# A change to a kernel

A Trainium2 kernel in Tile for eight cores. Each change is traced through the code before it is run; then its result is given, and at the end why.

## The inputs

From the reference program:

~~~python
D_MODEL = 1024
BATCH = 1
SEQ = 256
DEPTH = 2
GRID_W = 64
N_MEM = 256
HEAD_DIM = 64
NORM_EPS = 1e-6
MEM_HEADS = 4
MEM_DIM = MEM_HEADS * HEAD_DIM
MIX_DIM = D_MODEL - MEM_DIM
NA_HEADS = MIX_DIM // HEAD_DIM
NA_WIN_H = 8
NA_WIN_W = 16
NA_QBLK_W = 16
NA_KBLK_W = NA_QBLK_W + NA_WIN_W
NA_IN = 3 * MIX_DIM + MEM_DIM
GLA_HEADS = 4
GLA_DK = MIX_DIM // 2 // GLA_HEADS
GLA_DV = MIX_DIM // GLA_HEADS
GLA_GATE_RANK = 16
GLA_TAU = 16.0
GLA_CHUNK = 64
GLA_IN = 2 * GLA_HEADS * GLA_DK + 2 * MIX_DIM + 2 * GLA_GATE_RANK + MEM_DIM
N_GROUPS = 4
EXPERTS_PER_GROUP = 8
N_EXPERTS = N_GROUPS * EXPERTS_PER_GROUP
TOP_K = 2
EXPERT_FF = 512
MOE_BLOCK = 256
N_NA_LAYERS = (DEPTH + 1) // 2
N_GLA_LAYERS = DEPTH // 2
kernel_name = "hybrid_na_gla_hmoe_encoder"
_drawn_inputs = setup_float32
def setup_float32(seed: int = 0) -> dict:
    key = jax.random.key(0)
    ks = jax.random.split(key, 21)
    nrm = lambda k, shape, s: jax.random.normal(k, shape, jnp.float32) * s
    D = D_MODEL
    return {
        "x": nrm(ks[0], (BATCH, SEQ, D), 1.0),
        "mem": nrm(ks[1], (BATCH, N_MEM, D), 1.0),
        "mem_norm": 1.0 + nrm(ks[2], (D,), 0.02),
        "final_norm": 1.0 + nrm(ks[3], (D,), 0.02),
        "norm_mix": 1.0 + nrm(ks[4], (DEPTH, D), 0.02),
        "norm_ffn": 1.0 + nrm(ks[5], (DEPTH, D), 0.02),
        "w_mem_kv": nrm(ks[6], (DEPTH, D, 2 * MEM_DIM), D ** -0.5),
        "w_out": nrm(ks[7], (DEPTH, D, D), D ** -0.5),
        "na_w_in": nrm(ks[8], (N_NA_LAYERS, D, NA_IN), D ** -0.5),
        "na_rpb": nrm(ks[9], (N_NA_LAYERS, NA_HEADS, 2 * NA_WIN_H - 1, 2 * NA_WIN_W - 1), 0.1),
        "gla_w_in": nrm(ks[10], (N_GLA_LAYERS, D, GLA_IN), D ** -0.5),
        "gla_gate_up": nrm(ks[11], (N_GLA_LAYERS, 2, GLA_GATE_RANK, GLA_HEADS * GLA_DK), GLA_GATE_RANK ** -0.5),
        "gla_gate_bias": nrm(ks[12], (N_GLA_LAYERS, 2, GLA_HEADS * GLA_DK), 0.1),
        "gla_out_norm": 1.0 + nrm(ks[13], (N_GLA_LAYERS, GLA_DV), 0.02),
        "moe_w_group": nrm(ks[14], (DEPTH, D, N_GROUPS), D ** -0.5),
        "moe_b_group": nrm(ks[15], (DEPTH, N_GROUPS), 0.01),
        "moe_w_router": nrm(ks[16], (DEPTH, D, N_EXPERTS), D ** -0.5),
        "moe_b_router": nrm(ks[17], (DEPTH, N_EXPERTS), 0.01),
        "moe_w1": nrm(ks[18], (DEPTH, N_EXPERTS, D, EXPERT_FF), D ** -0.5),
        "moe_w3": nrm(ks[19], (DEPTH, N_EXPERTS, D, EXPERT_FF), D ** -0.5),
        "moe_w2": nrm(ks[20], (DEPTH, N_EXPERTS, EXPERT_FF, D), EXPERT_FF ** -0.5),
    }
def setup_float32(seed=0):
    import zlib
    import numpy as np
    out = dict(_drawn_inputs(seed))
    spreads = {}
    factors = {'mem_norm': 8.0,
     'final_norm': 27.043,
     'moe_b_group': 29.672,
     'na_rpb': 4.206,
     'gla_gate_up': 4.6,
     'gla_gate_bias': 8.0,
     'gla_out_norm': 31.44,
     'moe_b_router': 8.0,
     'norm_ffn': 2.672}
    for name, (base, spread) in spreads.items():
        noise = np.random.default_rng([zlib.crc32(name.encode()), seed]).standard_normal(out[name].shape)
        drawn = base * np.exp(spread * noise) if base else spread * noise
        out[name] = __import__('jax').numpy.asarray(drawn.astype(out[name].dtype))
    for name, factor in factors.items():
        out[name] = (out[name] * factor).astype(out[name].dtype)
    return out
def setup_inputs():
    return {k: jnp.asarray(v).astype(jnp.bfloat16) for k, v in setup_float32(0).items()}
~~~

## The kernel

This version passes the check below. Parts that the changes do not touch are left out, as marked.

~~~python
import numpy as np
from concourse import mybir
import concourse.bass as bass
A8 = ("core_a", "core_b", "hbm")
BF, F32, F16 = mybir.dt.bfloat16, mybir.dt.float32, mybir.dt.float16
AF = mybir.ActivationFunctionType
OP = mybir.AluOpType
X = mybir.AxisListType.X
G8 = [list(range(8))]
EPS = 1e-6
NEG = -30000.0
def input_shard_spec():
    return {
        "moe_w1": (None, A8, None, None),
        "moe_w3": (None, A8, None, None),
        "moe_w2": (None, A8, None, None),
        "w_out": (None, None, A8),
        "moe_w_group": (None, A8, None),
        "moe_w_router": (None, A8, None),
    }
def _consts():
    i = np.arange(128)
# ... lines 23 to 28 left out
    U = (i[:, None] < i[None, :]).astype(np.float32)
    iota = np.tile(np.arange(32, dtype=np.float32)[None, :] - 64.0, (128, 1))
    blk = (i[:, None] // 32 == np.arange(4)[None, :]).astype(np.float32)
    after = (c[None, :] >= i[:, None] % 64).astype(np.float32)
    before = (c[None, :] <= i[:, None] % 64).astype(np.float32)
# ... lines 34 to 37 left out
def kernel(tc, ins, outs):
    with tc.manual_schedule():
        _program(tc, ins, outs)
def _program(tc, ins, outs):
    nc = tc.nc
    V, S, P, T, SY = nc.vector, nc.scalar, nc.gpsimd, nc.tensor, nc.sync
    ET = mybir.EngineType
    ENGINES = [ET.PE, ET.Activation, ET.DVE, ET.SP, ET.Pool]
    SYNC = mybir.DependencyInfo(mybir.DependencyClass.Sync, mybir.DependencyReason.DATA)
# ... lines 47 to 49 left out
    with (
        tc.tile_pool(name="sb", bufs=1) as sb,
        tc.tile_pool(name="wt", bufs=4) as wt,
        tc.tile_pool(name="ps", bufs=8, space=bass.MemoryType.PSUM) as pp,
    ):
        def t(shape, dt, name, tag=None):
            return sb.tile(shape, dt, name=name, tag=tag or name)
        def ps(shape, dt, name):
            return pp.tile(shape, dt, name=name, tag="ps")
        wz = t([128, 512], BF, "wz")
        V.memset(wz[:], 0.0)
        def warm(n):
            w = ps([128, 512], F32, "w")
            for _ in range(n):
                T.matmul(w[:], wz[:, 0:128], wz[:], start=True, stop=True)
        xm = t([128, 2, 2, 1024], BF, "xm")
        x, mem = xm[:, 0], xm[:, 1]
        CA = t([128, 448], BF, "CA")
        CB = t([128, 292], BF, "CB")
# ... lines 69 to 72 left out
        S.dma_start(out=CA[:, 0:320], in_=dca[:, :])
# ... lines 74 to 121 left out
        after, before = CB[:, 164:228], CB[:, 228:292]
        onesb = t([128, 128], BF, "onesb")
        MU = t([128, 2, 256], BF, "MU")
        W1, W3, W2 = {}, {}, {}
        flight = []
        DEPTH = 4
        def wload(dst, src, after=None):
            d = SY.dma_start(out=dst, in_=src)
            if after is not None:
                tc.add_manual_dep(d.ins, after.ins.name, SYNC, reason="load behind the exchange")
            if len(flight) >= DEPTH:
                tc.add_manual_dep(d.ins, flight[-DEPTH].name, SYNC, reason="bounded weight loads in flight")
            flight.append(d.ins)
        def load_experts(l, after=None):
            for nm, D in (("w1", W1), ("w3", W3)):
                for e in range(4):
                    D[l, e] = wt.tile([128, 8, 512], BF, name=nm)
# ... lines 139 to 143 left out
            for e in range(4):
                W2[l, e] = wt.tile([128, 4, 1024], BF, name="w2")
# ... lines 146 to 162 left out
        def load_mixer_kv(after):
            wload(wl[:, :, 192:448], glw[:, :, bass.ds(hd * 192 + 768, 256)], after)
            wload(wl[:, :, 448:544], glw[:, :, bass.ds(pid * 96 + 1536, 96)])
            wload(wo1[:], w1o.rearrange("(p k) f -> p k f", k=8))
# ... lines 167 to 208 left out
        XH = t([128, 2, 8, 256], F16, "XH")
        XL = t([128, 2, 8, 256], F16, "XL")
        def rsqrt(dst, src, n):
            S.activation(dst, src, AF.Ln, bias=epst[:], scale=1.0 / n)
            S.activation(dst, dst, AF.Exp, scale=-0.5)
        def hilo(k2, a, g, hi, lo):
            xp = ps([128, 2, 256], F32, "xp")
            for kk in range(2):
                k = 2 * k2 + kk
                for i in range(2):
                    T.matmul(xp[:, kk, 128 * i:128 * i + 128], a[:, i, 128 * k:128 * k + 128], ident, start=True, stop=True)
            for kk in range(2):
                k = 2 * k2 + kk
                S.activation(hi[:, k], xp[:, kk], AF.Copy, scale=g[:, k:k + 1])
            for kk in range(2):
                k = 2 * k2 + kk
                V.scalar_tensor_tensor(lo[:, k], xp[:, kk], g[:, k:k + 1], hi[:, k], OP.mult, OP.subtract)
# ... lines 226 to 234 left out
        bias = t([128, 2, 2, 256], BF, "bias", "bias")
# ... lines 236 to 243 left out
        V.tensor_copy(rss[:], rs4[:, bass.ds(hi6v * 2, 2)])
        def own(a, k, c0, c1):
            return a[:, bass.ds(hi6t, 1), k, c0:c1].rearrange("p a f -> p (a f)")
        q_ps = ps([128, 256], F32, "q_ps")
        for k in range(8):
            T.matmul(q_ps[:], wq[:, k], XH[:, 0, k], start=(k == 0), stop=False)
            T.matmul(q_ps[:], wq[:, k], XL[:, 0, k], start=False, stop=(k == 7))
        k_ps = ps([128, 256], F32, "k_ps")
        for k in range(8):
            T.matmul(k_ps[:], wkk[:, k], own(XH, k, 0, 256), start=(k == 0), stop=False)
            T.matmul(k_ps[:], wkk[:, k], own(XL, k, 0, 256), start=False, stop=(k == 7))
        v_ps = [ps([128, 128], F32, "v_ps") for i in range(2)]
        def v_proj(i):
            for k in range(8):
                T.matmul(v_ps[i][:], own(XH, k, 128 * i, 128 * i + 128), wv[:, k], start=(k == 0), stop=False)
                T.matmul(v_ps[i][:], own(XL, k, 128 * i, 128 * i + 128), wv[:, k], start=False, stop=(k == 7))
        v_proj(0)
        def bcrow(cols, name):
            p = ps([128, 256], F32, name + "_ps")
            for i in range(2):
                T.matmul(p[:, 128 * i:128 * i + 128], cols[:, i:i + 1].to_broadcast([128, 128]), identf[:], start=True, stop=True)
            return p
        bcs_ps = bcrow(rss[:], "bcs")
        bcx_ps = bcrow(rsx, "bcx")
# ... lines 268 to 273 left out
        S.copy(bcs[:], bcs_ps[:])
        S.activation(bcx[:], bcx_ps[:], AF.Copy, scale=0.125)
        V.tensor_tensor(kT[:], k_ps[:], bcs[:], OP.mult)
        V.tensor_tensor(qT[:], q_ps[:], bcx[:], OP.mult)
# ... lines 278 to 280 left out
        for h in range(2):
            hh = slice(64 * h, 64 * h + 64)
            for qt in range(2):
                T.matmul(s_ps[h][:, qt], qT[hh, 128 * qt:128 * qt + 128], kT[hh, :], start=True, stop=False)
                T.matmul(s_ps[h][:, qt], Js[:], bias[:, h, qt], start=False, stop=True)
        v_proj(1)
        nm = [t([128, 2], F32, f"nm{h}") for h in range(2)]
        sm = [t([128, 2], F32, f"sm{h}") for h in range(2)]
        pr_ = [t([128, 2, 256], F32, f"pr{h}") for h in range(2)]
        p16 = [t([128, 2, 256], F16, f"p16{h}") for h in range(2)]
        pt = [t([128, 2, 256], F16, f"pt{h}") for h in range(2)]
        for h in range(2):
            V.tensor_reduce(nm[h][:], s_ps[h][:], X, OP.max, negate=True)
        for h in range(2):
            for qt in range(2):
                S.activation(pr_[h][:, qt], s_ps[h][:, qt], AF.Exp, bias=nm[h][:, qt:qt + 1], accum_out=sm[h][:, qt:qt + 1])
            S.activation(v0[:, h], v_ps[h][:], AF.Copy, scale=rss[:, h:h + 1])
        def norm_transpose(h):
            V.reciprocal(sm[h][:], sm[h][:])
            for qt in range(2):
                V.tensor_scalar(p16[h][:, qt], pr_[h][:, qt], sm[h][:, qt:qt + 1], None, OP.mult)
            tp = [ps([128, 256], F16, "tp") for kt in range(2)]
            for kt in range(2):
                for qt in range(2):
                    T.transpose(tp[kt][:, 128 * qt:128 * qt + 128], p16[h][:, qt, 128 * kt:128 * kt + 128], ident16[:])
            S.copy(pt[h][:, 0], tp[0][:])
            V.tensor_copy(pt[h][:, 1], tp[1][:])
        o_ps = ps([128, 256], F32, "o_ps")
        def pv(h):
            hh = slice(64 * h, 64 * h + 64)
            for kt in range(2):
                T.matmul(o_ps[hh, :], v0[:, kt, hh], pt[h][:, kt], start=(kt == 0), stop=(kt == 1))
# ... lines 313 to 317 left out
        S.copy(att0[:], o_ps[:])
        class Exchange:
            def __init__(self, outs):
                self.cm = tc.collective(replica_groups=G8, shared_outs=outs, sems=len(outs))
                self.cc, self.n = self.cm.__enter__(), 0
            def send(self, *moves):
                incs = []
                for dst, src, kw in moves:
                    sem = self.cc.sems[self.n]
                    self.n += 1
                    incs.append((sem, self.cc.remote_dma_broadcast_einops(dst, src, remote_sem=sem, **kw), dst))
                for sem, inc, dst in incs:
                    self.cc.wait_inc(sem, inc, acquire=[dst])
            def close(self):
                self.cm.__exit__(None, None, None)
        GATHER = dict(repeat="R p f -> S p R f")
        SCATTER = dict(rearrange="R p S f -> S p R f")
        ROWS = dict(repeat="R (q k) f -> S (R q) k f", sizes={"k": 8})
        def mixer_exchange(l, att_all, parts):
            pall = t([128, 8, 26], F32, f"pall{l}", "Tpall")
            xall = t([128, 8, 256], F16, f"xall{l}", "sh")
            mall = t([128, 8, 10], BF, f"mall{l}", "Tmall")
            return Exchange([att_all[z] for z in parts] + [pall[:], xall[:], mall[:]]), pall, xall, mall
        att_all = t([128, 8, 256], F16, "att_all0", "XL")
        xc, pall, xall, mall = mixer_exchange(0, att_all, [slice(0, 128)])
        xc.send((att_all[:], att0[:], ROWS))
        xs = t([128, 2, 128], BF, "xs")
        V.tensor_copy(xs[:], x[:, :, bass.ds(pidv * 128, 128)])
# ... lines 346 to 350 left out
        for l in range(2):
            V.tensor_scalar(gwr[:, l], wrt[:, l], gslf[:, l:l + 1], None, OP.mult)
        def mixer_tail(l, xc, pall, xall, att_all, wo, res, resT, yrecv, maps):
            pT = ps([128, 256], F32, "pT")
            pN = ps([128, 2, 128], F32, "pN")
            if l == 0:
                for i in range(2):
                    T.matmul(pT[:, 128 * i:128 * i + 128], xs[:, i], ident, start=(i == 0), stop=False, skip_group_check=True)
                T.matmul(pN[:].rearrange("p a b -> p (a b)"), ident, xs[:].rearrange("p a b -> p (a b)"), start=True, stop=False, skip_group_check=True)
            else:
                T.matmul(pT[:], identf[:], resT[:], start=True, stop=False, skip_group_check=True)
                T.matmul(pN[:].rearrange("p a b -> p (a b)"), identf[:], res[:].rearrange("p a b -> p (a b)"), start=True, stop=False, skip_group_check=True)
                for i in range(2):
                    for r in range(8):
                        T.matmul(pN[:, i], maps[:, r, 128 * i:128 * i + 128], yrecv[:, r], start=False, stop=False, skip_group_check=True)
            if l == 0:
                warm(6)
            for c in range(8):
                T.matmul(pT[:], wo[:, c], att_all[:, c], start=False, stop=(c == 7), skip_group_check=True)
            x1T = t([128, 256], F32, f"x1T{l}", "x1T0")
            sq = t([128, 256], F32, f"sq{l}", "Tsq")
            S.copy(x1T[:], pT[:])
            S.activation(sq[:], pT[:], AF.Square)
            for i in range(2):
                for c in range(8):
                    T.matmul(pN[:, i], att_all[:, c, 128 * i:128 * i + 128], wo[:, c], start=False, stop=(c == 7), skip_group_check=True)
                if i == 0:
                    lp = ps([128, 2, 37], F32, "lp")
# ... lines 379 to 390 left out
            V.tensor_copy(x1[:], pN[:])
            xc.send((pall[:], pay[:].rearrange("p r j c -> p r (j c)"), SCATTER),
                    (xall[:], x1h[:].rearrange("p a b -> p (a b)"), GATHER))
            return x1, x1h, x1T
        def route(l, xc, pall, mall):
            lg = t([128, 2, 13], F32, f"lg{l}", "Tlg")
# ... lines 397 to 401 left out
            L = t([128, 2, 12], F32, f"L{l}", "TL")
# ... lines 403 to 424 left out
            V.tensor_tensor(ex[:, :, 8:12], gl, gmx[:].unsqueeze(2).to_broadcast([128, 2, 4]), OP.subtract)
            S.activation(ex[:], ex[:], AF.Exp)
            S.preload_act_table(AF.Silu)
            pm = pmx[l][:, 0:8].rearrange("p (i e) -> p i e", i=2)
            V.scalar_tensor_tensor(pm, mk[:], -64.0, pos[:, 0:2], OP.mult, OP.add)
            V.tensor_reduce(pmx[l][:, 8:9], pos[:, 2], X, OP.max)
            xc.send((mall[:], pmx[l][:], GATHER))
            xc.close()
            Sx = t([128, 2, 128], F16, f"Sx{l}", "TSx")
            for i in range(2):
                V.tensor_tensor(Sx[:, i].rearrange("p (e s) -> p e s", e=4), pm[:, i].unsqueeze(2).to_broadcast([128, 4, 32]),
                                iota.unsqueeze(1).to_broadcast([128, 4, 32]), OP.is_equal)
            V.tensor_tensor(msk[:], el, m8[:, :, 1:2].to_broadcast([128, 2, 8]), OP.is_ge)
            V.tensor_tensor(ex[:, :, 0:8], ex[:, :, 0:8], msk[:], OP.mult)
            den = t([128, 2, 2], F32, f"den{l}", "Tden")
            V.tensor_reduce(den[:, :, 0], ex[:, :, 0:8], X, OP.add)
            V.tensor_reduce(den[:, :, 1], ex[:, :, 8:12], X, OP.add)
            tot = t([128, 2], F32, f"tot{l}", "Ttot")
            V.tensor_tensor(tot[:], den[:, :, 0], den[:, :, 1], OP.mult)
            V.reciprocal(tot[:], tot[:])
            rg = t([128, 2, 5], F16, f"rg{l}", "Trg")
            V.tensor_copy(rg[:, :, 0], rst[:])
            V.tensor_tensor(rg[:, :, 1:5], ex[:, :, bass.ds((pidv % 2) * 4, 4)], tot[:].unsqueeze(2).to_broadcast([128, 2, 4]), OP.mult)
            pf = t([128, 2, 4], F32, f"pf{l}", "Tpf")
            V.scalar_tensor_tensor(pf[:], mk[:], -512.0, pos[:, 0:2], OP.mult, OP.add)
            return Sx, rg, pf
        def experts(l, Sx, rg, pf, mall, xall, behind, extra):
            xg = t([128, 8, 128], F16, f"xg{l}", "xl")
            ysb = t([128, 1024], F16, f"ysb{l}", "junk")
            ysx = t([128, 1024], F16, f"ysx{l}", "bias")
            a1 = t([128, 512], F32, f"a1{l}", "Ta1")
            a2 = t([128, 512], F16, f"a2{l}", "Ta2")
            aT = t([128, 4, 128], F16, f"aT{l}", "TaT")
            sv = t([128, 2], F32, f"sv{l}", "Tsv")
            gsel = t([128, 4], F32, f"gsel{l}", "Tgsel")
            wg = t([128, 256], F16, f"wg{l}", "pr1")
            over_xm = t([128, 2, 8, 2, 128], F16, f"over_xm{l}", "xm")
            ysend, yx = over_xm[:, 0], over_xm[:, 1]
            cg = t([128, 1], mybir.dt.int32, f"cg{l}", "Tcg")
            Sall = t([128, 2, 8, 128], F16, f"Sall{l}", "azmz")
            maps = t([128, 8, 256], F16, f"maps{l}", "Tmaps")
            def up(W):
                dst = ps([128, 512], F32, "h")
                for k in range(8):
                    for e in range(4):
                        es = slice(32 * e, 32 * e + 32)
                        T.matmul(dst[es, :], xg[:, k, es], W[l, e][:, k], start=(k == 0), stop=(k == 7), tile_position=(0, 32 * e))
                return dst
            def gather():
                gp = [ps([128, 4, 128], F32, "gp") for _ in range(2)]
                for k in range(8):
                    for i in range(2):
                        T.matmul(gp[k // 4][:, k % 4], xall[:, k, 128 * i:128 * i + 128], Sx[:, i], start=(i == 0), stop=(i == 1))
                V.tensor_tensor(xg[:, 0:4], gp[0][:], gffn[l][:, 0:4].unsqueeze(2).to_broadcast([128, 4, 128]), OP.mult)
                for k in range(4, 8):
                    S.activation(xg[:, k], gp[1][:, k - 4], AF.Copy, scale=gffn[l][:, k:k + 1])
                svp = ps([128, 5], F32, "svp")
                for i in range(2):
                    T.matmul(svp[:], Sx[:, i], rg[:, i], start=(i == 0), stop=(i == 1))
                V.tensor_copy(sv[:, 0:1], svp[:, 0:1])
                V.scalar_tensor_tensor(gsel[:], svp[:, 1:5], 1.0, blk, OP.mult, OP.mult, accum_out=sv[:, 1:2])
            def hidden(between=lambda: None):
                h1 = up(W1)
                S.activation(a1[:], h1[:], AF.Silu, scale=sv[:, 0:1])
                between()
                h3 = up(W3)
                for hh in range(2):
                    ap_ = ps([128, 2, 128], F16, "ap_")
                    c0 = slice(256 * hh, 256 * hh + 256)
                    V.scalar_tensor_tensor(a2[:, c0], h3[:, c0], sv[:, 0:1], a1[:, c0], OP.mult, OP.mult)
                    for f in (2 * hh, 2 * hh + 1):
                        T.transpose(ap_[:, f % 2], a2[:, 128 * f:128 * f + 128], ident16[:])
                    S.copy(aT[:, 2 * hh:2 * hh + 2], ap_[:])
                return [ps([128, 512], F32, "yy") for n in range(2)]
            def down(yy, c0, c1):
                n, o = c0 // 512, c0 % 512
                for f in range(4):
                    for e in range(4):
                        es = slice(32 * e, 32 * e + 32)
                        T.matmul(yy[n][es, o:o + c1 - c0], aT[:, f, es], W2[l, e][:, f, c0:c1], start=(f == 0), stop=(f == 3), tile_position=(0, 32 * e), skip_group_check=True)
            def gated(dst, yy, c0, c1):
                n, o = c0 // 512, c0 % 512
                return V.tensor_scalar(dst[:, c0:c1], yy[n][:, o:o + c1 - c0], sv[:, 1:2], None, OP.mult)
            reg = []
            def read_counts():
                V.tensor_reduce(cg[:], mall[:, :, 8], X, OP.max)
                reg.append(nc.values_load(cg[0:1, 0:1], engines=ENGINES, min_val=0, max_val=256,
                                          skip_runtime_bounds_check_because="a count of the 256 tokens"))
                for i in range(2):
                    V.tensor_tensor(Sall[:, i].rearrange("p r (e s) -> p r e s", e=4), mall[:, :, 4 * i:4 * i + 4].unsqueeze(3).to_broadcast([128, 8, 4, 32]),
                                    iota.unsqueeze(1).unsqueeze(1).to_broadcast([128, 8, 4, 32]), OP.is_equal)
            gather()
            yy = hidden(read_counts)
            down(yy, 0, 512)
            gated(ysb, yy, 0, 512)
            for r in range(0, 8, 2):
                mp = ps([128, 2, 256], F16, "mp")
                for u in range(2):
                    for i in range(2):
                        T.transpose(mp[:, u, 128 * i:128 * i + 128], Sall[:, i, r + u], ident16[:])
                S.copy(maps[:, r:r + 2], mp[:])
            for c0 in (512, 768):
                down(yy, c0, c0 + 256)
                last = gated(ysb, yy, c0, c0 + 256)
            S.preload_act_table_set("natural_log_exp_and_others")
            behind(last)
            over = reg[0]
            recv = t([128, 3104], F16, f"recv{l}", "XL")
            yrecv = recv[:, 0:1024].rearrange("p (r f) -> p r f", r=8)
            land = [recv[:, a:b].bitcast(F32).rearrange("p (r f) -> p r f", r=8) for a, b in (((1024, 3104),), ((1024, 2064), (2064, 3104)))[l]]
            ec = Exchange([yrecv, yx] + land)
            ec.send((yrecv, ysb[:].rearrange("p (s f) -> p s f", s=8), SCATTER))
            prm = t([128, 2, 4], F32, f"prm{l}", "Tprm")
            with tc.If(over > 32, preferred_fallthrough_block=False):
                V.memset(ysend, 0.0)
                V.tensor_scalar(prm[:], pf[:], 1.0, 448.0, OP.mult, OP.add)
                with tc.For_i(32, over, 32):
                    V.tensor_scalar(prm[:], prm[:], 1.0, -32.0, OP.mult, OP.add)
                    for i in range(2):
                        V.tensor_tensor(Sx[:, i].rearrange("p (e s) -> p e s", e=4), prm[:, i].unsqueeze(2).to_broadcast([128, 4, 32]),
                                        iota.unsqueeze(1).to_broadcast([128, 4, 32]), OP.is_equal)
                    gather()
                    wp = ps([128, 256], F16, "wp")
                    for i in range(2):
                        T.transpose(wp[:, 128 * i:128 * i + 128], Sx[:, i], ident16[:])
                    V.tensor_copy(wg[:], wp[:])
                    yy = hidden()
                    for n in range(2):
                        nn = slice(512 * n, 512 * n + 512)
                        down(yy, 512 * n, 512 * n + 512)
                        gated(ysx, yy, 512 * n, 512 * n + 512)
                        for i in range(2):
                            cp = ps([128, 512], F32, "cp")
                            T.matmul(cp[:], wg[:, 128 * i:128 * i + 128], ysx[:, nn], start=True, stop=True)
                            V.tensor_tensor(ysend[:, 4 * n:4 * n + 4, i], ysend[:, 4 * n:4 * n + 4, i], cp[:].rearrange("p (a b) -> p a b", a=4), OP.add)
                ec.send((yx, ysend, dict(rearrange="R p S i f -> S p R i f")))
                extra(yx)
                S.preload_act_table_set("natural_log_exp_and_others")
            ec.n = 2
            return yrecv, maps, ec, land
        def sum_natural(yx):
            p = ps([128, 2, 128], F32, "xn")
            for r in range(8):
                T.matmul(p[:].rearrange("p a b -> p (a b)"), ident16[:], yx[:, r].rearrange("p a b -> p (a b)"), start=(r == 0), stop=(r == 7))
            return p
        def extra0(yx):
            p = sum_natural(yx)
            V.tensor_tensor(x1[:], x1[:], p[:], OP.add)
            p = ps([128, 2, 128], F32, "xt")
            for i in range(2):
                for r in range(8):
                    T.matmul(p[:, i], yx[:, r, i], ident16[:], start=(r == 0), stop=(r == 7))
            V.tensor_tensor(x1T[:], x1T[:], p[:].rearrange("p a b -> p (a b)"), OP.add)
        def extra1(yx):
            p = sum_natural(yx)
            V.tensor_tensor(x3h[:], x3h[:], p[:], OP.add)
        x1, _, x1T = mixer_tail(0, xc, pall, xall, att_all, wo0, None, None, None, None)
        warm(12)
        rt = route(0, xc, pall, mall)
        yrecv, maps, ec, (hall,) = experts(0, *rt, mall, xall, load_mixer_kv, extra0)
        V.tensor_copy(gu[:], gub[:])
        x2T = t([128, 256], F32, "x2T", "qT")
# ... lines 587 to 590 left out
        for i in range(2):
            for r in range(8):
                T.matmul(yT[i][:], yrecv[:, r], maps[:, r, 128 * i:128 * i + 128], start=False, stop=(r == 7))
        pay2 = t([128, 130], F32, "pay2", "Tpay")
        sq2 = t([128, 256], F32, "sq2", "Tsq")
# ... lines 596 to 605 left out
        load_experts(1, gate)
        ec.send((hall, pay2[:], GATHER))
        ec.close()
        bcm_ps = bcrow(rsm, "bcm")
        S.copy(bcm[0:64], bcm_ps[0:64])
# ... lines 611 to 624 left out
        V.tensor_reduce(s1[:], hall[:, :, 128:130].rearrange("p r i -> p i r"), X, OP.add)
        rs1 = t([128, 2], F32, "rs1")
        rsqrt(rs1[:], s1[:], 1024)
        z_ps = [ps([128, 256], F32, "z_ps") for d in range(2)]
        for d in range(2):
# ... lines 630 to 634 left out
        rtok = t([128, 2, 2, 32], F16, "rtok")
        V.tensor_tensor(rtok[:, :, 0], r_ps[:], rs1[:].unsqueeze(2).to_broadcast([128, 2, 32]), OP.mult)
        for i in range(2):
            V.scalar_tensor_tensor(rtok[:, i, 1], r_ps[:, i], rs1[:, i:i + 1], rtok[:, i, 0], OP.mult, OP.subtract)
        nrs = t([128, 2], F32, "nrs")
        V.tensor_scalar(nrs[:], rs1[:], -1.0, None, OP.mult)
        rsq = t([128, 2], F32, "rsq")
        V.tensor_tensor(rsq[:], rs1[:], rs1[:], OP.mult)
        def projT(p, cols, m, k0=0, k1=8):
            for k in range(k0, k1):
                T.matmul(p[0:m], wl[:, k, cols:cols + m], hT[k], start=(k == 0), stop=(k == 7))
# ... lines 646 to 662 left out
        C = t([96, 514], F32, "C")
# ... lines 664 to 667 left out
        S.activation(az[:, 0], z_ps[0][0:96], AF.Abs)
        S.activation(az[:, 0], az[:, 0], AF.Exp, scale=-1.0)
        S.activation(az[:, 1], z_ps[1][0:96], AF.Abs)
        S.activation(az[:, 0], az[:, 0], AF.Ln, bias=1.0)
        S.activation(az[:, 1], az[:, 1], AF.Exp, scale=-1.0)
        S.activation(az[:, 1], az[:, 1], AF.Ln, bias=1.0)
        for d in range(2):
            V.tensor_scalar(mz[:, d], z_ps[d][0:96], 0.0, None, OP.min)
        gv_ps = ps([128, 2, 192], F32, "gv_ps")
        for i in range(2):
            for k in range(8):
                T.matmul(gv_ps[:, i], hT[k][:, 128 * i:128 * i + 128], wl[:, k, 192:384], start=(k == 0), stop=(k == 7))
        ms_ps = ps([128, 2, 256], F32, "ms_ps")
        gg_ps = ps([128, 2, 96], F32, "gg_ps")
        for i in range(2):
            for k in range(8):
                T.matmul(gg_ps[:, i], hT[k][:, 128 * i:128 * i + 128], wl[:, k, 448:544], start=(k == 0), stop=(k == 7))
        def cview(off, dims):
            a = C[:]
            return bass.AP(a.tensor, a.offset + off, [list(a.ap[0])] + [list(z) for z in dims])
        def c4(ap):
            return ap.rearrange("p (a b) -> p a b", b=64)
        nref = t([96, 2, 3], F32, "nref")
        D = t([96, 2, 256], F32, "D", "Tbig2")
        DK = t([96, 2, 192], F32, "DK", "Tbig3")
        EQ = t([96, 2, 256], F32, "EQ", "junk")
        EK = t([96, 2, 256], F32, "EK", "xl")
        st = t([96, 2, 384], F32, "st", "xm")
        v1 = t([128, 2, 192], F16, "v1")
        eg = t([128, 2, 96], F32, "eg")
        gg = t([128, 2, 96], F32, "gg")
        nm1 = t([128, 2], F32, "nm1")
        sm1 = t([128, 2], F32, "sm1")
        at = ps([128, 2, 256], F32, "at")
        db = ps([128, 2, 64], F32, "db")
        so_, sq_, sc_ = {}, {}, {}
        for J in range(3):
            so_[0, J] = (0, 192, 320)[J]
            sq_[0, J] = slice(64 * (J + 1), 256)
            sc_[0, J] = slice(1 + 64 * (J + 1), 257)
            so_[1, J] = (0, 64, 192)[J]
            sq_[1, J] = slice(0, 64 * (J + 1))
            sc_[1, J] = slice(257, 257 + 64 * (J + 1))
        def stv(d, J):
            w = sq_[d, J].stop - sq_[d, J].start
            return st[:, d, so_[d, J]:so_[d, J] + w]
        def half(ch):
            return slice(64 * (ch % 2), 64 * (ch % 2) + 64)
        def scan(d):
            base = 1 + 256 * d
            if d == 0:
                V.tensor_tensor_scan(C[:, 1:257], az[:, 0], mz[:, 0], 0.0, OP.add, OP.subtract)
            else:
                V.tensor_tensor_scan(C[:, 258:514], mz[:, 1], az[:, 1], 0.0, OP.add, OP.subtract)
            V.tensor_scalar(nref[:, d], cview(64 + 257 * d, [[64, 3]]), 1.0 / 16, None, OP.mult)
            V.tensor_tensor(c4(D[:, d]), cview(base, [[64, 4], [1, 64]]), cview(32 + 257 * d, [[64, 4], [0, 64]]), OP.subtract)
            V.tensor_tensor(c4(DK[:, d]), cview(1 + 320 * d, [[64, 3], [1, 64]]), cview(64 + 257 * d, [[64, 3], [0, 64]]), OP.subtract)
        def decay(d):
            for J in range(3):
                S.activation(stv(d, J), C[:, sc_[d, J]], AF.Exp, bias=nref[:, d, J:J + 1], scale=-1.0 / 16)
            S.activation(DK[:, d], DK[:, d], AF.Exp, scale=1.0 / 16)
            S.activation(EK[:, d], D[:, d], AF.Exp, scale=1.0 / 16)
            S.activation(EQ[:, d], D[:, d], AF.Exp, scale=-1.0 / 16)
        def keys(d):
            (P if d == 0 else V).tensor_tensor(DK[:, d], DK[:, d], k1[:, 0:192] if d == 0 else k1[:, 64:256], OP.mult)
            P.tensor_tensor(EK[:, d], EK[:, d], k1[:], OP.mult)
        def queries(d):
            for J in range(3):
                V.tensor_tensor(stv(d, J), stv(d, J), q1[:, sq_[d, J]], OP.mult)
            if d == 1:
                keys(1)
            (P if d == 0 else V).tensor_tensor(EQ[:, d], EQ[:, d], q1[:], OP.mult)
        def scores(d):
            for J in range(3):
                T.matmul(at[half(J + d), (J + d) // 2, sq_[d, J]], DK[:, d, 64 * J:64 * J + 64], stv(d, J), start=True, stop=True)
            for ch in range(4):
                c0 = slice(64 * ch, 64 * ch + 64)
                dst = at[half(ch), ch // 2, c0] if d == 0 else db[half(ch), ch // 2, :]
                T.matmul(dst, EK[:, d, c0], EQ[:, d, c0], start=True, stop=True)
        scan(0)
        decay(0)
# ... lines 749 to 751 left out
        scan(1)
        decay(1)
        queries(0)
        for qt in range(2):
            T.matmul(ms_ps[:, qt], mqT[:, 128 * qt:128 * qt + 128], mkT[:], start=True, stop=True)
        scores(0)
        queries(1)
        for i in range(2):
            S.activation(v1[:, i], gv_ps[:, i], AF.Copy, scale=rs1[:, i:i + 1])
        for i in range(2):
            V.tensor_scalar(eg[:, i], gg_ps[:, i], nrs[:, i:i + 1], 80.0, OP.mult, OP.min)
        V.tensor_reduce(nm1[:], ms_ps[:], X, OP.max, negate=True)
        V.tensor_tensor(nm1[:], nm1[:], rs1[:], OP.mult)
        scores(1)
        S.activation(eg[:], eg[:], AF.Exp)
        S.activation(eg[:], eg[:], AF.Ln, bias=1.0)
        S.activation(eg[:], eg[:], AF.Exp, scale=-1.0)
        for qt in range(2):
            S.activation(pr_[0][:, qt], ms_ps[:, qt], AF.Exp, bias=nm1[:, qt:qt + 1], scale=rs1[:, qt:qt + 1], accum_out=sm1[:, qt:qt + 1])
        P.tensor_tensor(eg[:], eg[:], onb[:].unsqueeze(1).to_broadcast([128, 2, 96]), OP.mult)
        AT = t([128, 2, 256], F16, "AT", "bias")
        tb = t([128, 2, 64], F16, "tb")
        for jt in range(2):
            V.scalar_tensor_tensor(AT[:, jt], at[:, jt], rs1[:, jt:jt + 1], MU[:, jt], OP.mult, OP.mult)
        for jt in range(2):
            V.scalar_tensor_tensor(tb[:, jt], db[:, jt], rs1[:, jt:jt + 1], before, OP.mult, OP.mult)
        for i in range(2):
            V.scalar_tensor_tensor(gg[:, i], gg_ps[:, i], rsq[:, i:i + 1], eg[:, i], OP.mult, OP.mult)
        V.reciprocal(sm1[:], sm1[:])
        for qt in range(2):
            V.tensor_scalar(p16[0][:, qt], pr_[0][:, qt], sm1[:, qt:qt + 1], None, OP.mult)
        go_ps = [ps([128, 192], F32, "go_ps") for i in range(2)]
        for i in range(2):
            for jt in range(2):
                T.matmul(go_ps[i][:], AT[:, jt, 128 * i:128 * i + 128], v1[:, jt], start=(jt == 0), stop=False, skip_group_check=True)
            for u in range(2):
                pu = slice(64 * u, 64 * u + 64)
                T.matmul(go_ps[i][pu, :], tb[pu, i], v1[pu, i], start=False, stop=(u == 1), skip_group_check=True)
        tp = ps([128, 2, 256], F16, "tp")
        for kt in range(2):
            for qt in range(2):
                T.transpose(tp[:, kt, 128 * qt:128 * qt + 128], p16[0][:, qt, 128 * kt:128 * kt + 128], ident16[:])
        so = t([128, 2], F32, "so")
        for i in range(2):
            S.activation(junk2[:, 0:192], go_ps[i][:], AF.Square, scale=rs1[:, i:i + 1], accum_out=so[:, i:i + 1])
        ro = t([128, 2], F32, "ro")
        rsqrt(ro[:], so[:], 192)
        V.tensor_copy(pt[0][:], tp[:])
        mo_ps = ps([128, 256], F32, "mo_ps")
        for kt in range(2):
            T.matmul(mo_ps[96:128], mv[:, kt], pt[0][:, kt], start=(kt == 0), stop=(kt == 1), tile_position=(0, 96))
        mx = t([128, 2, 96], F16, "mx")
        for i in range(2):
# ... lines 805 to 813 left out
        xc, pall, xall, mall = mixer_exchange(1, att_all, parts)
        xc.send(*[(att_all[z], att1[z], ROWS) for z in parts])
        _, x3h, _ = mixer_tail(1, xc, pall, xall, att_all, wo1, x1, x2T, yrecv, maps)
        warm(12)
        rt = route(1, xc, pall, mall)
        yrecv, maps, ec, fall = experts(1, *rt, mall, xall, lambda last: None, extra1)
        yn = [ps([128, 128], F32, "yn") for i in range(2)]
        for i in range(2):
            T.matmul(yn[i][:], ident16[:], x3h[:, i], start=True, stop=False)
        pay4 = [t([128, 65], F32, f"pay4{i}", ("Tpay", "pay41")[i]) for i in range(2)]
        for i in range(2):
            for r in range(8):
                T.matmul(yn[i][:], maps[:, r, 128 * i:128 * i + 128], yrecv[:, r], start=False, stop=(r == 7))
            S.activation(junk2[:, 128 * i:128 * i + 128], yn[i][:], AF.Square, accum_out=pay4[i][:, 64:65])
            V.tensor_tensor(pay4[i][:, 0:64].bitcast(F16), yn[i][:], fnb[:], OP.mult)
        ec.send(*[(fall[i], pay4[i][:], GATHER) for i in range(2)])
        ec.close()
        s4 = t([128, 2], F32, "s4")
        r4 = t([128, 2], F32, "r4")
        ob = t([128, 2, 1024], BF, "ob", "xl")
        def stat(eng, i):
            eng.tensor_reduce(s4[:, i:i + 1], fall[i][:, :, 64], X, OP.add)
            rsqrt(r4[:, i:i + 1], s4[:, i:i + 1], 1024)
        def scaled(eng, i, c0, c1):
            dst = ob[:, i, 128 * c0:128 * c1].rearrange("p (r c) -> p r c", c=128)
            src = fall[i][:, c0:c1, 0:64].bitcast(F16)
            if eng is S:
                S.activation(dst, src, AF.Copy, scale=r4[:, i:i + 1])
            else:
                eng.tensor_scalar(dst, src, r4[:, i:i + 1], None, OP.mult)
        def store(eng, i, c0, c1):
            eng.dma_start(out=outs[0][0, 128 * i:128 * i + 128, 128 * c0:128 * c1], in_=ob[:, i, 128 * c0:128 * c1])
        stat(V, 0)
        scaled(V, 0, 0, 4)
# ... lines 848 to 857 left out
~~~

## The check

Each version is built for the chip and then run in the instruction-level simulator with its race detector on. The run must end, and the outputs must be finite and agree with the reference within bounds. A version can fail by a data race, a semaphore race, a deadlock, NaN or inf, wrong values, a read of memory that it has not written, or a refusal by the build. The simulator fills memory that was never written with NaN and refuses most reads of bytes that still belong to an earlier tile. Tile gives a tile its slot at its first write; tiles of one tag take their slots in the order in which the code first writes them, while other ready work may be reordered; a deadlock over slots is found when the kernel is built.

## Change 1, to the kernel above

~~~diff
--- before.py
+++ after.py
@@ -449,28 +449,33 @@
             V.scalar_tensor_tensor(pf[:], mk[:], -512.0, pos[:, 0:2], OP.mult, OP.add)
             return Sx, rg, pf
         def experts(l, Sx, rg, pf, mall, xall, behind, extra):
-            xg = t([128, 8, 128], F16, f"xg{l}", "xl")
             ysb = t([128, 1024], F16, f"ysb{l}", "junk")
             ysx = t([128, 1024], F16, f"ysx{l}", "bias")
-            a1 = t([128, 512], F32, f"a1{l}", "Ta1")
-            a2 = t([128, 512], F16, f"a2{l}", "Ta2")
-            aT = t([128, 4, 128], F16, f"aT{l}", "TaT")
-            sv = t([128, 2], F32, f"sv{l}", "Tsv")
-            gsel = t([128, 4], F32, f"gsel{l}", "Tgsel")
             wg = t([128, 256], F16, f"wg{l}", "pr1")
+            class Work:
+                def __init__(self, n, tags):
+                    self.xg = t([128, 8, 128], F16, f"xg{n}{l}", tags[0])
+                    self.a1 = t([128, 512], F32, f"a1{n}{l}", tags[1])
+                    self.a2 = t([128, 512], F16, f"a2{n}{l}", tags[2])
+                    self.aT = t([128, 4, 128], F16, f"aT{n}{l}", tags[3])
+                    self.sv = t([128, 2], F32, f"sv{n}{l}", "Tsv" + n)
+                    self.gsel = t([128, 4], F32, f"gsel{n}{l}", "Tgsel" + n)
+            main = Work("m", ("xl", "Ta1", "Ta2", "TaT"))
+            more = Work("x", ("C", "pr0", "Tbig2", "Tbig3"))
             over_xm = t([128, 2, 8, 2, 128], F16, f"over_xm{l}", "xm")
             ysend, yx = over_xm[:, 0], over_xm[:, 1]
             cg = t([128, 1], mybir.dt.int32, f"cg{l}", "Tcg")
             Sall = t([128, 2, 8, 128], F16, f"Sall{l}", "azmz")
             maps = t([128, 8, 256], F16, f"maps{l}", "Tmaps")
-            def up(W):
+            def up(w, W):
                 dst = ps([128, 512], F32, "h")
                 for k in range(8):
                     for e in range(4):
                         es = slice(32 * e, 32 * e + 32)
-                        T.matmul(dst[es, :], xg[:, k, es], W[l, e][:, k], start=(k == 0), stop=(k == 7), tile_position=(0, 32 * e))
+                        T.matmul(dst[es, :], w.xg[:, k, es], W[l, e][:, k], start=(k == 0), stop=(k == 7), tile_position=(0, 32 * e))
                 return dst
-            def gather():
+            def gather(w):
+                xg, sv, gsel = w.xg, w.sv, w.gsel
                 gp = [ps([128, 4, 128], F32, "gp") for _ in range(2)]
                 for k in range(8):
                     for i in range(2):
@@ -483,11 +488,12 @@
                     T.matmul(svp[:], Sx[:, i], rg[:, i], start=(i == 0), stop=(i == 1))
                 V.tensor_copy(sv[:, 0:1], svp[:, 0:1])
                 V.scalar_tensor_tensor(gsel[:], svp[:, 1:5], 1.0, blk, OP.mult, OP.mult, accum_out=sv[:, 1:2])
-            def hidden(between=lambda: None):
-                h1 = up(W1)
+            def hidden(w, between=lambda: None):
+                a1, a2, aT, sv = w.a1, w.a2, w.aT, w.sv
+                h1 = up(w, W1)
                 S.activation(a1[:], h1[:], AF.Silu, scale=sv[:, 0:1])
                 between()
-                h3 = up(W3)
+                h3 = up(w, W3)
                 for hh in range(2):
                     ap_ = ps([128, 2, 128], F16, "ap_")
                     c0 = slice(256 * hh, 256 * hh + 256)
@@ -495,16 +501,15 @@
                     for f in (2 * hh, 2 * hh + 1):
                         T.transpose(ap_[:, f % 2], a2[:, 128 * f:128 * f + 128], ident16[:])
                     S.copy(aT[:, 2 * hh:2 * hh + 2], ap_[:])
-                return [ps([128, 512], F32, "yy") for n in range(2)]
-            def down(yy, c0, c1):
-                n, o = c0 // 512, c0 % 512
+            def down(w, c0, c1):
+                yy = ps([128, 512], F32, "yy")
                 for f in range(4):
                     for e in range(4):
                         es = slice(32 * e, 32 * e + 32)
-                        T.matmul(yy[n][es, o:o + c1 - c0], aT[:, f, es], W2[l, e][:, f, c0:c1], start=(f == 0), stop=(f == 3), tile_position=(0, 32 * e), skip_group_check=True)
-            def gated(dst, yy, c0, c1):
-                n, o = c0 // 512, c0 % 512
-                return V.tensor_scalar(dst[:, c0:c1], yy[n][:, o:o + c1 - c0], sv[:, 1:2], None, OP.mult)
+                        T.matmul(yy[es, 0:c1 - c0], w.aT[:, f, es], W2[l, e][:, f, c0:c1], start=(f == 0), stop=(f == 3), tile_position=(0, 32 * e))
+                return yy
+            def gated(w, dst, yy, c0, c1):
+                return V.tensor_scalar(dst[:, c0:c1], yy[:, 0:c1 - c0], w.sv[:, 1:2], None, OP.mult)
             reg = []
             def read_counts():
                 V.tensor_reduce(cg[:], mall[:, :, 8], X, OP.max)
@@ -513,27 +518,17 @@
                 for i in range(2):
                     V.tensor_tensor(Sall[:, i].rearrange("p r (e s) -> p r e s", e=4), mall[:, :, 4 * i:4 * i + 4].unsqueeze(3).to_broadcast([128, 8, 4, 32]),
                                     iota.unsqueeze(1).unsqueeze(1).to_broadcast([128, 8, 4, 32]), OP.is_equal)
-            gather()
-            yy = hidden(read_counts)
-            down(yy, 0, 512)
-            gated(ysb, yy, 0, 512)
+            gather(main)
+            hidden(main, read_counts)
+            gated(main, ysb, down(main, 0, 512), 0, 512)
             for r in range(0, 8, 2):
                 mp = ps([128, 2, 256], F16, "mp")
                 for u in range(2):
                     for i in range(2):
                         T.transpose(mp[:, u, 128 * i:128 * i + 128], Sall[:, i, r + u], ident16[:])
                 S.copy(maps[:, r:r + 2], mp[:])
-            for c0 in (512, 768):
-                down(yy, c0, c0 + 256)
-                last = gated(ysb, yy, c0, c0 + 256)
-            S.preload_act_table_set("natural_log_exp_and_others")
-            behind(last)
+            gated(main, ysb, down(main, 512, 768), 512, 768)
             over = reg[0]
-            recv = t([128, 3104], F16, f"recv{l}", "XL")
-            yrecv = recv[:, 0:1024].rearrange("p (r f) -> p r f", r=8)
-            land = [recv[:, a:b].bitcast(F32).rearrange("p (r f) -> p r f", r=8) for a, b in (((1024, 3104),), ((1024, 2064), (2064, 3104)))[l]]
-            ec = Exchange([yrecv, yx] + land)
-            ec.send((yrecv, ysb[:].rearrange("p (s f) -> p s f", s=8), SCATTER))
             prm = t([128, 2, 4], F32, f"prm{l}", "Tprm")
             with tc.If(over > 32, preferred_fallthrough_block=False):
                 V.memset(ysend, 0.0)
@@ -543,24 +538,30 @@
                     for i in range(2):
                         V.tensor_tensor(Sx[:, i].rearrange("p (e s) -> p e s", e=4), prm[:, i].unsqueeze(2).to_broadcast([128, 4, 32]),
                                         iota.unsqueeze(1).to_broadcast([128, 4, 32]), OP.is_equal)
-                    gather()
+                    gather(more)
                     wp = ps([128, 256], F16, "wp")
                     for i in range(2):
                         T.transpose(wp[:, 128 * i:128 * i + 128], Sx[:, i], ident16[:])
                     V.tensor_copy(wg[:], wp[:])
-                    yy = hidden()
+                    hidden(more)
                     for n in range(2):
                         nn = slice(512 * n, 512 * n + 512)
-                        down(yy, 512 * n, 512 * n + 512)
-                        gated(ysx, yy, 512 * n, 512 * n + 512)
+                        gated(more, ysx, down(more, 512 * n, 512 * n + 512), 512 * n, 512 * n + 512)
                         for i in range(2):
                             cp = ps([128, 512], F32, "cp")
                             T.matmul(cp[:], wg[:, 128 * i:128 * i + 128], ysx[:, nn], start=True, stop=True)
                             V.tensor_tensor(ysend[:, 4 * n:4 * n + 4, i], ysend[:, 4 * n:4 * n + 4, i], cp[:].rearrange("p (a b) -> p a b", a=4), OP.add)
-                ec.send((yx, ysend, dict(rearrange="R p S i f -> S p R i f")))
+                xx = Exchange([yx])
+                xx.send((yx, ysend, dict(rearrange="R p S i f -> S p R i f")))
+                xx.close()
                 extra(yx)
-                S.preload_act_table_set("natural_log_exp_and_others")
-            ec.n = 2
+            S.preload_act_table_set("natural_log_exp_and_others")
+            recv = t([128, 3104], F16, f"recv{l}", "XL")
+            yrecv = recv[:, 0:1024].rearrange("p (r f) -> p r f", r=8)
+            land = [recv[:, a:b].bitcast(F32).rearrange("p (r f) -> p r f", r=8) for a, b in (((1024, 3104),), ((1024, 2064), (2064, 3104)))[l]]
+            ec = Exchange([yrecv] + land)
+            behind(gated(main, ysb, down(main, 768, 1024), 768, 1024))
+            ec.send((yrecv, ysb[:].rearrange("p (s f) -> p s f", s=8), SCATTER))
             return yrecv, maps, ec, land
         def sum_natural(yx):
             p = ps([128, 2, 128], F32, "xn")
@@ -698,6 +699,7 @@
         gg = t([128, 2, 96], F32, "gg")
         nm1 = t([128, 2], F32, "nm1")
         sm1 = t([128, 2], F32, "sm1")
+        prm1 = t([128, 2, 256], F32, "prm1", "pr0")
         at = ps([128, 2, 256], F32, "at")
         db = ps([128, 2, 64], F32, "db")
         so_, sq_, sc_ = {}, {}, {}
@@ -767,7 +769,7 @@
         S.activation(eg[:], eg[:], AF.Ln, bias=1.0)
         S.activation(eg[:], eg[:], AF.Exp, scale=-1.0)
         for qt in range(2):
-            S.activation(pr_[0][:, qt], ms_ps[:, qt], AF.Exp, bias=nm1[:, qt:qt + 1], scale=rs1[:, qt:qt + 1], accum_out=sm1[:, qt:qt + 1])
+            S.activation(prm1[:, qt], ms_ps[:, qt], AF.Exp, bias=nm1[:, qt:qt + 1], scale=rs1[:, qt:qt + 1], accum_out=sm1[:, qt:qt + 1])
         P.tensor_tensor(eg[:], eg[:], onb[:].unsqueeze(1).to_broadcast([128, 2, 96]), OP.mult)
         AT = t([128, 2, 256], F16, "AT", "bias")
         tb = t([128, 2, 64], F16, "tb")
@@ -779,7 +781,7 @@
             V.scalar_tensor_tensor(gg[:, i], gg_ps[:, i], rsq[:, i:i + 1], eg[:, i], OP.mult, OP.mult)
         V.reciprocal(sm1[:], sm1[:])
         for qt in range(2):
-            V.tensor_scalar(p16[0][:, qt], pr_[0][:, qt], sm1[:, qt:qt + 1], None, OP.mult)
+            V.tensor_scalar(p16[0][:, qt], prm1[:, qt], sm1[:, qt:qt + 1], None, OP.mult)
         go_ps = [ps([128, 192], F32, "go_ps") for i in range(2)]
         for i in range(2):
             for jt in range(2):
~~~

### Trace

1. Hunks in order.
 (a) `experts`: six working tiles move into `class Work`. `main` uses tags xl, Ta1, Ta2, TaT; `more` uses C, pr0, Tbig2, Tbig3; sv and gsel use Tsvm/Tsvx and Tgselm/Tgselx.
 (b) `up`, `gather` and `hidden` take `w`.
 (c) `hidden` no longer returns two `yy` banks. `down` allocates one bank per call, writes from column 0 and drops `skip_group_check`. `gated` reads `yy[:, 0:c1 - c0]`.
 (d) The main path does columns 0:512 and 512:768 before the If, and 768:1024 after it.
 (e) `recv`, `land` and `ec` move behind the If. `yx` leaves `ec` and gets its own `xx`, opened and closed inside the If. `ec.n = 2` goes.
 (f) One natural_log preload after the If replaces one before it and one inside it.
 (g) `prm1`, tag pr0, replaces `pr_[0]` in the layer 1 softmax.

2. Python scope. `Work.__init__` uses `t` and `l`. Both are names of enclosing functions, so the method closes over them. `gather` rebinds `xg, sv, gsel` from `w`. `hidden` binds `a1, a2, aT, sv`. `down` and `gated` use `w.aT` and `w.sv`. Is any bare old name left? `up` has `w.xg`, and the loop body names `wg`, `ysx`, `Sx`, `prm`, `ysend` and other tiles, but no old one. None is left.

3. Sizes under the reused tags, per partition.
 - xg is 8·128·2 = 2048 B, against C's 514·4 = 2056 B.
 - a1 is 2048 B, against pr0's 2·256·4 = 2048 B.
 - a2 is 1024 B, against D's 2048 B.
 - aT is 1024 B, against DK's 2·192·4 = 1536 B.
 No slot grows. New space is only Tsvx and Tgselx (tiles of 8 B and 16 B), so a space sum is skipped.

4. Order of first writes for each tag.
 - C: xgx0 in the layer 0 If, the scan's `C` after it, xgx1 in layer 1's If. `C` is last read by `decay(1)`, before `experts(1)`.
 - pr0: `pr_[0]`, a1x0, `prm1`, a1x1. `pr_[0]` is last read on the printed lines in `norm_transpose(0)`, before the exchange. Would a layer 1 read of `pr_[0]` now hit a dead tile? Both printed uses, the Exp write and the `tensor_scalar` read, are renamed to `prm1`; that closes it on the printed lines.
 - Tbig2 and Tbig3: a2x0 and aTx0 precede D and DK, and a2x1 and aTx1 follow them.
 Lines that may use these tags elsewhere are left out.
 The name "prm1" also belongs to the layer 1 `prm` tile, but its tag is Tprm, and slots go by tag. Names such as "yy" and "tp" repeat too, though those share one tag; nothing printed says that a repeated name is refused.

5. Why a second set is needed: main's aT and sv must survive the If, because `down(main, 768, 1024)` reads `w.aT` and `gated` reads `w.sv[:, 1:2]` afterwards. In the loop, `gather(more)` writes more.xg, more.sv and more.gsel; `hidden(more)` writes a1, a2 and aT of `more`. Tags TaT and Tsvm are not written in the If. Main's values survive every trip, so the last quarter uses the right gates. `W2[l, e]` also stays, since `load_experts(1, gate)` comes much later.

6. Is every new tile written before it is read? In one trip `gather(more)` writes xg 0:4 by V and 4:8 by S, sv column 0 by `tensor_copy`, column 1 by `accum_out`, and gsel. `up(w, W1)` reads xg; Silu writes a1; a2 is written in halves 0:256 and 256:512; aT in halves 0:2 and 2:4. `gated(more, ...)` reads sv column 1. All are complete. For over = 70 the trips are 32 and 64; each rewrites all of `more`. The loop's back edge is a full barrier by default, so the second trip's writes cannot overtake the first's reads.

7. PSUM in `down`. Four e-groups are open together, one per quadrant of one bank, with starts at f = 0. The Trainium skill's PSUM page says that `first_mm` clears the bank only on the quadrants written, so e = 1 does not clear e = 0's bits. Without `skip_group_check`, is there a check to trip? Each call has one group per quadrant in a fresh tile, with the last f stopping it. The two halves of one bank that once shared `yy[1]` now lie in different tiles. Columns 0:256 are written and `gated` reads exactly 0:256 for the calls 512:768 and 768:1024; 512 columns of fp32 fill one bank in the others. Closed.

8. PSUM slots: 8 banks under "ps". At a peak in the loop, gp takes two, svp one, wp one; then h, h, ap_, yy and cp follow in the order of their uses. No `yy` stays live across the If now. The last `down` takes its bank after the branch and is freed by its `gated`. There is no cycle among these.

9. Branch agreement. `xx` is a collective inside `tc.If(over > 32)`. If one core entered and another did not, ready signals or receives would hang. `cg` is the max over r of `mall[:, :, 8]`, and mall came from a GATHER of all eight `pmx`. Each core reads partition 0 of the same eight contributions, so `over` is equal everywhere. All five engines load the register (`ENGINES`). So all cores take `xx` together or skip it together.

10. Semaphore indices. `xx` has one out and one sem: send uses sems[0], n = 1. `ec = Exchange([yrecv] + land)`: in layer 0 there are 2 sems, yrecv takes 0, hall takes 1. In layer 1 there are 3: yrecv 0, fall[0] 1, fall[1] 2. No index skips or overruns, so removing `ec.n = 2` agrees with the shorter list. `xc.close()` in `route` and `xx.close()` end their collectives before the next opens. Whether the builder accepts a collective opened under an If is not stated; the earlier form already sent inside the If.

11. Landing memory. yx is the second half of over_xm, tag xm. The first write is now `V.memset(ysend, 0.0)` in the If, ahead of `Exchange([yx])`. yx is a shared out of `xx`, and `extra(yx)` reads it only after `wait_inc` with `acquire=[dst]`. In layer 1 the preceding xm holder is `att_all`, whose last readers, in `mixer_tail`, lie before. If the branch is skipped, nobody reads yx.

12. recv, tag XL, is first written after the If, in layer 0 still after att_all, read in `mixer_tail`. ysb columns 768:1024 are written before `ec.send`, which reads all 1024. `behind(...)` receives the instruction returned by `gated`, outside the If, so its `.ins.name` is usable for the weight loads.

13. Activation tables: `route` preloads Silu, main uses Silu, the loop uses Silu again, then one preload follows the If on both paths. Later Ln/Exp find their set.

14. `extra0` adds into x1 and x1T inside the If after `xx.close()`; later readers come after the If. The layer 1 softmax writes `prm1` for both qt before `tensor_scalar` reads them.

15. Weighing: no fault follows from the printed lines. The riskiest new access is the exchange into yx under the branch, closed by the gathered count in `cg` that makes the branch uniform, and by `acquire=[dst]`. What remains is builder behaviour for a conditional collective and unseen uses of the reused tags. The forecast is a pass.

Verdict before the run: it passes the check (chance of passing: 75 in 100).

### Result

The version passed the check.

## Why change 1 passed

A near version deadlocked:

~~~text
concourse.bass_interp.DeadlockException: Deadlock detected!
Tile a1x0_649 (needed by I-834, BassTileConditionalBlock from kernel.py::533) is waiting for a slot of tag 'pr0' of pool 'sb' (bufs=1); all of that tag's slots are held by pr0_457.
If the tiles on a line above must be live at the same time, raise bufs= for their tag or give some of them another tag.
Core 0, ins I-1041, InstLoadActFuncSet from kernel.py::558 deadlocked waiting for instruction I-834, BassTileConditionalBlock from kernel.py::533 to start in instruction I-1041
[cut]
~~~

From that version to this one:

~~~diff
--- before.py
+++ after.py
@@ -700,4 +700,5 @@
         nm1 = t([128, 2], F32, "nm1")
         sm1 = t([128, 2], F32, "sm1")
+        prm1 = t([128, 2, 256], F32, "prm1", "pr0")
         at = ps([128, 2, 256], F32, "at")
         db = ps([128, 2, 64], F32, "db")
@@ -769,5 +770,5 @@
         S.activation(eg[:], eg[:], AF.Exp, scale=-1.0)
         for qt in range(2):
-            S.activation(pr_[0][:, qt], ms_ps[:, qt], AF.Exp, bias=nm1[:, qt:qt + 1], scale=rs1[:, qt:qt + 1], accum_out=sm1[:, qt:qt + 1])
+            S.activation(prm1[:, qt], ms_ps[:, qt], AF.Exp, bias=nm1[:, qt:qt + 1], scale=rs1[:, qt:qt + 1], accum_out=sm1[:, qt:qt + 1])
         P.tensor_tensor(eg[:], eg[:], onb[:].unsqueeze(1).to_broadcast([128, 2, 96]), OP.mult)
         AT = t([128, 2, 256], F16, "AT", "bias")
@@ -781,5 +782,5 @@
         V.reciprocal(sm1[:], sm1[:])
         for qt in range(2):
-            V.tensor_scalar(p16[0][:, qt], pr_[0][:, qt], sm1[:, qt:qt + 1], None, OP.mult)
+            V.tensor_scalar(p16[0][:, qt], prm1[:, qt], sm1[:, qt:qt + 1], None, OP.mult)
         go_ps = [ps([128, 192], F32, "go_ps") for i in range(2)]
         for i in range(2):
~~~

The place most likely to break was tag `pr0`, one slot shared by `pr_[0]`, the overflow tile `a1` of `more` and the layer 1 softmax. `sb` has `bufs=1`, so a later tile of the tag gets the slot only after the last access of the earlier one.

The change gives `more` the tags `("C", "pr0", "Tbig2", "Tbig3")`, so `a1x0` needs the slot in layer 0's conditional block. In the near version the layer 1 lines still wrote and read `pr_[0]`, after that block. The message names the pair: `a1x0_649`, needed by I-834, waits for the slot that `pr0_457` holds. `pr0_457` could not be released before its layer 1 accesses, and those come behind the block; I-1041, the table load after the If, waits for I-834. That is a cycle, found while building.

The line `prm1 = t([128, 2, 256], F32, "prm1", "pr0")` and the two renamed uses cut it: on the printed lines `pr_[0]` now ends in `norm_transpose(0)`, then `a1x0`, `prm1` and `a1x1` take the slot in turn. Before the change `pr_[0]` could live into layer 1, because overflow trips reused the main set's `Ta1`. The deciding rule is that Tile releases a tile only after all its accesses; the message shows the slot still held by `pr0_457`.

On a chip. No chip run of this version is shown, and a pass in the simulator leaves that open.

The trace in hindsight. Step 4 decided it: it asked whether a layer 1 read of `pr_[0]` would hit a dead tile and closed it on both renamed uses. The real failure would be a slot wait at build time, not a read of stale bytes; the closing lines are the same.

Step 8 is false in "h, h, ap_, yy and cp": a trip has two `ap_`, two `yy` and four `cp`. Its claim "There is no cycle" was not derived, though the pass bears it out.

Step 10 left open a collective opened under an If; the pass settles that the builder accepts it, but nothing printed shows whether the run took that arm. Step 4 left open unseen users of the tags; the pass settles those for the build. Step 7's group check is settled too, for this run.

To carry over. When a tile inside a conditional block takes a tag with one slot, list every later access to the tag's earlier holder; any access that is held behind the block, as `tc.manual_schedule()` holds it here, makes a slot cycle, so give later uses a tile of their own, give one of the tiles another tag or raise `bufs`.
